# A change to a kernel

A Trainium2 kernel in raw Bass. Each change is traced through the code before it is run; then its result is given, and at the end why.

## The inputs

From the reference program:

~~~python
D_MODEL = 1024
BATCH = 1
SEQ = 512
DEPTH = 1
DA_HEADS = 8
DA_HEAD_DIM = 64
DA_V_DIM = 2 * DA_HEAD_DIM
DA_QK_W = DA_HEADS * 2 * DA_HEAD_DIM
DA_V_W = DA_HEADS * DA_V_DIM
Q_BLOCK = 128
DIL_PAIRS = ((128, 1), (512, 4), (2048, 16))
DIL_HEADS_PER_GROUP = 4
DIL_HEADS = DIL_HEADS_PER_GROUP * len(DIL_PAIRS)
DIL_HEAD_DIM = 64
DIL_W = DIL_HEADS * DIL_HEAD_DIM
DIL_OUT_W = DIL_HEADS_PER_GROUP * DIL_HEAD_DIM
N_BRANCH = 2
IN_COLS = 2 * DA_QK_W + DA_V_W + 3 * DIL_W + N_BRANCH * D_MODEL
ROPE_THETA = 500000.0
ROT_DIM = 16
D_FF = 2816
EPS = 1e-6
NEG = -1e30
DEPTH_2 = 2
N_EVEN = (DEPTH_2 + 1) // 2
N_ODD = DEPTH_2 // 2
ROPE_THETA_2 = 10000.0
BLOCK = 128
A_HEADS = 8
A_KV_HEADS = 2
A_GROUP = A_HEADS // A_KV_HEADS
A_HEAD_DIM = D_MODEL // 16
A_WINDOW = 128
A_WIDTH = A_HEADS * A_HEAD_DIM
A_KV_WIDTH = A_KV_HEADS * A_HEAD_DIM
B_WIDTH = D_MODEL // 2
POOL_WINDOWS = (2, 4, 8, 16)
B_GROUPS = len(POOL_WINDOWS)
B_GROUP_DIM = B_WIDTH // B_GROUPS
C_HEADS = 8
def setup_inputs(seed=0):
    out = dict(first_inputs(seed))
    for name, value in second_inputs(seed + 1).items():
        if name != "x":
            out[name + "_2"] = value
    return out
def setup_inputs(seed=0):
    import zlib
    import numpy as np
    out = dict(_drawn_inputs(seed))
    spreads = {}
    factors = {'g_post_ffn2': 3.168,
     'e_norm_mix_2': 6.667,
     'e_sink_2': 8.0,
     'e_pool_scale_2': 7.427,
     'o_norm_mix_2': 3.296,
     'o_g_cq_2': 21.602,
     'o_g_ckv_2': 59.238,
     'o_conv_b_2': 51.587,
     'o_lru_ba_2': 200.0,
     'o_lru_bx_2': 200.0,
     'norm_mlp_2': 9.907,
     'final_norm_2': 23.114}
    for name, (base, spread) in spreads.items():
        noise = np.random.default_rng([zlib.crc32(name.encode()), seed]).standard_normal(out[name].shape)
        drawn = base * np.exp(spread * noise) if base else spread * noise
        out[name] = __import__('jax').numpy.asarray(drawn.astype(out[name].dtype))
    for name, factor in factors.items():
        out[name] = (out[name] * factor).astype(out[name].dtype)
    return out
~~~

## The kernel

This version passes the check below. Parts that the changes do not touch are left out, as marked.

~~~python
import concourse.bass as bass
from concourse import mybir
from contextlib import ExitStack
import numpy as np
S = 512
D = 1024
FF1 = 2816
FF2 = 4096
EPS = 1e-6
NEG = -1e30
COLS = ["g_pre_ffn1:8", "g_post_ffn1:8", "g_pre_mix:8", "g_post_mix:8", "g_pre_ffn2:8", "g_post_ffn2:8",
        "g_subln:1", "e_norm:8", "pool_scale:4", "o_norm:8", "g_cq:2", "g_ckv:1", "conv_w:16", "conv_b:4",
        "ba:8", "bx:8", "lam:8", "norm_mlp:16", "final:8", "sink:8", "inv:1", "sign:1", "lamv:4"]
def col_places():
    at, out = 0, {}
# ... lines 16 to 32 left out
    def add(key, mat, k0, kts, c0, w):
        plan.append((key, mat, k0, kts, c0, w))
    def col(tag, mat, n, kt=8, k_from=0):
# ... lines 36 to 58 left out
    for kind, n in DILATED_ORDER:
# ... lines 60 to 76 left out
    for kind, n in EVEN_ORDER:
# ... lines 78 to 122 left out
        self.i, self.free, self.was = i, (), ()
class Ring:
    def __init__(self, slots, free=()):
# ... lines 126 to 130 left out
        return all(s.free is None for s in self.slots)
    def take(self):
        n = len(self.slots)
        for _ in range(n):
            s = self.slots[self.i % n]
            self.i += 1
            if s.free is not None:
                s.was, s.free = s.free, None
                return s
        raise AssertionError("every buffer is in use")
class Tile:
    def __init__(self, slot, x, m, k0):
        self.slot, self.bank, self.was, self.x, self.m, self.k0, self.end = slot, slot.i, slot.was, x, m, k0, None
    def freed(self, *events):
        self.slot.free = events
def work_order():
# ... lines 147 to 149 left out
    def put(*a):
        steps.append(a)
    bank = [Slot(i) for i in range(8)]
    G, SB, TB, MB = Ring(bank[0:6]), Ring(bank[2:6]), Ring(bank[6:7]), Ring(bank[7:8])
    T, FT, SSR, SMR = Ring(range(4)), Ring(range(2)), Ring(range(1)), Ring(range(8))
    def share_banks(n):
        G.slots = bank[0:n]
    def out_banks(n):
        SB.slots = bank[2:6] if n == 1 else bank[3:5]
        MB.slots = bank[7:8] if n == 1 else [bank[5], bank[7]]
    state = {"split": 0}
    closed = set()
# ... lines 162 to 171 left out
    def opened(key):
        c = CH[key]
        split_while(c + NW)
        assert state["split"] > c, key
        return c
    def feat(keys, x, ring=None, m=128, k_from=0):
        t = Tile((ring or G).take(), x, m, k_from)
        k = k_from
        for ci, key in enumerate(keys):
            c = opened(key)
            kts = plan[c][3]
            last = ci == len(keys) - 1
            if kts > 4:
                put("mm", t, c, 0, 4, k, last)
                yield
                put("mm", t, c, 4, kts, k + 4, last)
            else:
                put("mm", t, c, 0, kts, k, last)
            k += kts
            closed.add(c)
            t.end = ("used", c)
            yield
        return t
# ... lines 195 to 226 left out
    class Sum:
        def __init__(self, norm, ring=None):
            s = (ring or SSR).take()
            self.norm, self.slot, self.first, self.waiting, self.tok = norm, s, True, None, s.was
            self.where = ("ssb" if ring is None else "lt", s.i)
            self.j = 0
            open_sums[norm] = self
        def square(self, src, *after, ring=None, where="tmps"):
            assert not self.waiting
            if self.first:
                q, at = self.slot, self.where
                put("square", (self.norm, self.j), src, at, (*self.slot.was, *after))
                self.tok, self.first = (("sq", (self.norm, self.j)),), False
            else:
                q = (ring or T).take()
                at = (where, q.i)
                put("square", (self.norm, self.j), src, at, (*q.was, *after))
                self.waiting = q, at, (("sq", (self.norm, self.j)),)
            self.j += 1
        def late(self):
            if self.waiting:
                q, at, tok = self.waiting
                self.waiting = None
                key = (self.norm, self.j)
                put("sumsq", key, self.where, at, (*tok, *self.tok))
                self.tok = (("ss", key),)
                q.free = (("ss", key),)
        def add(self, src, *after, ring=None, where="tmps"):
            self.late()
            self.square(src, *after, ring=ring, where=where)
        def terms(self):
            out = [(self.where, self.tok)]
            if self.waiting:
                out.append((self.waiting[1], self.waiting[2]))
            return out
    def sums_taken(norm):
        s = open_sums[norm]
        s.slot.free = (("sums", norm),)
        if s.waiting:
            s.waiting[0].free = (("sums", norm),)
    def rstd_spread(norm, n, ring=None):
# ... lines 268 to 272 left out
        b.free = (("var", norm),)
        b = ring.take()
        put("spread", norm, b.i, b.was, ("sm", q.i))
        q.free = (("spread", norm),)
# ... lines 277 to 280 left out
    def post_norm(s, norm, after, nxt, hfree, natural=False):
# ... lines 282 to 297 left out
        b.free = (("post", (s, 7)),)
# ... lines 299 to 309 left out
        for ks, ns in (((0, 1, 2), range(some)), ((0, 1, 2), range(some, len(keys))), ((3, 4, 5), range(len(keys)))):
# ... lines 311 to 326 left out
        u.free = (("gated", (s, f)),)
        q.free = (("v_lo", (s, f)),)
    def ffn(s, tag, nxt, natural, afree, yfree, extra):
        end = None
        after = [None] * 8
# ... lines 332 to 377 left out
        ang, kq = FT.take(), FT.take()
# ... lines 379 to 390 left out
    def fill(n):
        for _ in range(n):
            if filler["gen"] is None:
                return
            try:
                next(filler["gen"])
            except StopIteration:
                filler["gen"] = None
    def ensure(key):
        while key not in done:
# ... lines 401 to 403 left out
    late = []
    def pipeline(units, n1, n2, ahead=False, tp=2, av=3):
        live = [None] * (av + 1)
        owed = 0.0
        units = list(units)
        def advance(u):
            if u is not None:
                next(u, None)
        for u in units + [None] * av:
            live = [u] + live[:av]
            if ahead:
                advance(live[1])
            advance(live[0])
            owed += n1
            fill(int(owed))
            owed -= int(owed)
            if not ahead:
                advance(live[1])
            advance(live[av])
            for l in list(late):
                try:
                    next(l)
                except StopIteration:
                    late.remove(l)
            advance(live[tp])
            owed += n2
            fill(int(owed))
            owed -= int(owed)
            advance(live[tp])
        for l in late:
            for _ in l:
                pass
        late.clear()
# ... lines 437 to 459 left out
    end = ffn(0, "f1", 1, False, (), (), rotary())
    guard = (end, *x_at[7])
    QK = Ring(range(8), guard)
    EB = Ring(range(6), guard)
# ... lines 464 to 483 left out
    def rope(kind, key, t, after, pool=True):
        r, s = FT.take(), FT.take()
        put("rope", kind, key, t.bank, r.i, s.i, (t.end, *r.was, *s.was, *after), pool)
        name = "roped" if pool else "roped_v"
# ... lines 488 to 499 stand in the diff
        for h in range(8):
            yield from qk_tile(("qa", h, 0))
            yield from qk_tile(("ka", h, 0))
# ... lines 503 to 507 left out
    fill(9)
    heads = {}
    def diff_unit(h, i):
        u = (h, i)
# ... lines 512 to 521 stand in the diff
        put("diff_soft", u, r.i, [e.i for e in es])
        r.free = es[1].free = (("soft", ("diff", u)),)
# ... lines 524 to 559 stand in the diff
    token_major("vd", 0, 4, 512, 0, va_free)
    token_major("vd", 1, 2, 256, 512, va_free)
    def gated_a(n, where, free):
        t = yield from feat([("ga", n, 0)], ("h", 1))
# ... lines 564 to 571 left out
        for kind, n in DILATED_ORDER:
# ... lines 573 to 579 left out
    SB.slots, TB.slots = bank[2:5], bank[5:7]
    def dil_unit(j, i):
        u = (j, i)
        qs = [ensure(("qd", 2 * g + j // 2, 0)) for g in range(3)]
        ks = [ensure(("kd", 2 * g + j // 2, 0)) for g in range(3)]
        e0, r = EB.take(), SMR.take()
# ... lines 586 to 591 left out
        b0.free, b1.free = (("masked", ("dil", u, 0)),), (("masked", ("dil", u, 1)),)
        yield
        put("soft", ("dil", u), ("eb768", e0.i), 768, r.i)
        r.free = (("soft", ("dil", u)),)
        yield
        et = EB.take()
# ... lines 598 to 602 left out
        et.free = (("out", ("dil", u)),)
# ... lines 604 to 607 left out
    pipeline((dil_unit(j, i) for j in range(4) for i in range(4)), 1, 1, True)
    fill(10 ** 6)
    share_banks(6)
    SB.slots, TB.slots = bank[2:6], bank[6:7]
# ... lines 612 to 626 left out
        s2.free = (("merged", n),)
# ... lines 628 to 631 left out
    after = []
# ... lines 633 to 638 left out
    end = t.end
    post_norm(1, ("y", 1), after, 2, (end, h_end))
    end = ffn(2, "f2", 3, True, (end,), (*x_at[7],), iter(()))
# ... lines 642 to 645 left out
        for kind, g in EVEN_ORDER[2:]:
# ... lines 647 to 686 left out
    tb = TB.take()
    put("ev_turn", v.i, tb.i, tb.was, R.norm, R.half, guard)
    v.free = (("ev_turn", 0),)
    tb.free = (("ve", 3),)
# ... lines 691 to 695 left out
        es, r, bs = EB2.take(), SMR.take(), [SB.take(), SB.take()]
# ... lines 697 to 701 left out
        r.free = (("soft", ("even", u)),)
        yield
        et = ET2.take()
# ... lines 705 to 711 left out
        et.free = (("out", ("even", u)),)
# ... lines 713 to 715 left out
    pipeline((even_unit(n, i) for n in range(4) for i in range(4)), 1.6, 0)
# ... lines 717 to 720 left out
    end = residual(4, ("cat", 3), lambda n: [("eo", n, 0)], (end_h,))
# ... lines 722 to 751 left out
    end = mlp(0, 4, end, 5)
# ... lines 753 to 764 left out
    LT = Ring(range(9), (("softplus", 0), *guard))
    def latent(which, ts):
        norm = ("lat", which)
        s, qs = Sum(norm, LT), []
# ... lines 769 to 779 left out
        b.free = (("var", norm),)
# ... lines 781 to 783 left out
        r.free = (("spread", norm),)
# ... lines 785 to 789 left out
        b.free = (("lat_out", (which, len(qs) - 1)),)
# ... lines 791 to 795 left out
        for kk in range(0, 8, 2):
# ... lines 797 to 800 left out
        t.end = ("used", c)
# ... lines 802 to 854 left out
        xc.free = (("lru_ix", (tl, 1)),)
# ... lines 856 to 869 left out
        h0.free = h1.free = xg.free = (("gelu_out", tl),)
        yield
        put("parts", ("cat", 5, 4 + tl), ("lt", q.i), (("gelu_out", tl),), guard)
        q.free = (("p_lo", ("cat", 5, 4 + tl)),)
# ... lines 874 to 893 left out
        g.free = (("vo", tt),)
# ... lines 895 to 899 left out
        tok = rope(("oq", q.i), ("oq", h), t, q.was)
        t.freed(("oq_copy", h), ("shuffled", ("oq", h)))
        q.tok = (("oq_copy", h), tok)
# ... lines 903 to 907 left out
        k.tok = (("ok_copy", h), ("kr_copy", 2))
# ... lines 909 to 915 left out
        qs, ks = ensure(("oq", h)), ensure(("ok", h))
        es, r, b = EB3.take(), SMR.take(), SB.take()
# ... lines 918 to 920 left out
        b.free = (("exp", ("odd", u)),)
        yield
        put("soft", ("odd", u), es.i if isinstance(es.i, tuple) else ("ssb", es.i), S, r.i)
        r.free = (("soft", ("odd", u)),)
        yield
        et = T.take()
# ... lines 927 to 932 left out
        et.free = (("out", ("odd", u)),)
# ... lines 934 to 975 left out
        for _ in old:
            yield
    filler["gen"] = stream_odd()
    pipeline((odd_unit(h, i) for h in range(8) for i in range(4)), 0.9, 0.9, tp=3, av=5)
# ... lines 980 to 983 left out
    end = residual(6, ("cat", 5), lambda n: [("oo", n, 0)], (end_h,), 3)
# ... lines 985 to 992 left out
        self.sem, self.n, self.at = sem, 0, {}
    def up(self, key):
        self.n += 1
        if Mark.counting:
            assert key not in self.at, key
            self.at[key] = self.n
        assert self.at[key] == self.n, key
        return self.sem, 1
    def now(self):
        return self.sem, self.n
# ... lines 1003 to 1007 left out
    def up(self):
        self.n += 1
        return self.sem, 1
    def now(self):
        return self.sem, self.n
# ... lines 1013 to 1015 left out
    def wait_ge(self, sem, n):
        if self.seen.get(id(sem), 0) < n:
            self.seen[id(sem)] = n
            self.engine.wait_ge(sem, n)
class Dry:
    def then_inc(self, sem, n):
        return self
    def wait_ge(self, sem, n):
        pass
# ... lines 1025 to 1028 left out
def program(nc, t):
    f32, f32r, i32 = mybir.dt.float32, mybir.dt.float32r, mybir.dt.int32
    A = mybir.AluOpType
    F = mybir.ActivationFunctionType
    AX = mybir.AxisListType
    MUL, ADD, SUB, MAX, MIN = A.mult, A.add, A.subtract, A.max, A.min
# ... lines 1035 to 1040 left out
    ctx = ExitStack()
    with ctx:
        def sb(name, shape, dt=f32, where=ctx):
            return where.enter_context(nc.sbuf_tensor(name, shape, dt))
        marks = {}
        def mark(name):
            marks[name] = Mark(ctx.enter_context(nc.semaphore("s_" + name)))
            return marks[name]
        def at(event):
            return marks[event[0]][event[1]]
# ... lines 1051 to 1057 left out
        tmps = sb("tmps", [128, 4, S])
        ftmps = sb("ftmps", [128, 2, S])
        ssb = sb("ssb", [128, 1, S])
        rb = sb("rb", [128, S])
        rc = sb("rc", [128, S])
        rs = sb("rs", [128, S])
        ident = sb("ident", [128, 128])
        ones = sb("ones", [128, 128])
        sm = sb("sm", [128, 64])
        dcols = sb("dcols", [128, 32])
# ... lines 1068 to 1074 stand in the diff
                if n:
                    ahl[s] = [sb(tag + "hi", [128, n, S], f32r, ph), sb(tag + "lo", [128, n, S], f32r, ph)]
        mix = ExitStack()
        oahi = sb("oahi", [128, 8, S], f32r, mix)
        oalo = sb("oalo", [128, 8, S], f32r, mix)
        odhi = sb("odhi", [128, 2, S], f32r, mix)
        odlo = sb("odlo", [128, 2, S], f32r, mix)
        mg = sb("mg", [128, 2, S], where=mix)
        with ExitStack() as ph:
            qk = sb("qk", [128, 8, S], where=ph)
# ... lines 1085 to 1090 stand in the diff
        mix.close()
        with ExitStack() as ph:
            chi = sb("chi", [128, 8, S], f32r, ph)
            clo = sb("clo", [128, 8, S], f32r, ph)
# ... lines 1095 to 1120 left out
        va_v = ya[:, :, :].rearrange("p a b -> p (a b)").rearrange("p (t n) -> p t n", t=4)
# ... lines 1122 to 1140 left out
        def DC(j, n=1):
            return dcols[:, j:j + n]
        def SM(i, a, n=1):
            return sm[:, 8 * i + a:8 * i + a + n]
        def gain(s, j):
            return {0: lambda: C("g_pre_ffn1", j), 1: lambda: C("g_pre_mix", j), 2: lambda: C("g_pre_ffn2", j),
                    3: lambda: C("e_norm", j), 4: lambda: C("norm_mlp", j), 5: lambda: C("o_norm", j),
# ... lines 1148 to 1153 stand in the diff
              for n in ("cols", "ident", "pos", "m0", "m12", "c2", "s2", "mw", "icnt", "c3", "s3")}
        ldx = [ctx.enter_context(nc.semaphore(f"s_ld_x{j}")) for j in range(8)]
        s_raw = [ctx.enter_context(nc.semaphore(f"s_raw{i}")) for i in range(NR)]
        s_out = ctx.enter_context(nc.semaphore("s_stored"))
        hi, lo, used = mark("hi"), mark("lo"), mark("used")
        h_hi, h_lo = mark("h_hi"), mark("h_lo")
        sq, ss = mark("sq"), mark("ss")
        sums, spread = mark("sums"), mark("spread")
        var, rstd, rbm = mark("var"), mark("rstd"), mark("rb")
        x_dve, x_pool, x_in = mark("x_dve"), mark("x_pool"), mark("x_in")
        ones_set, dcols_set = mark("ones_set"), mark("dcols_set")
        post, final = mark("post"), mark("final")
        g_scaled, u_scaled, silu, gated = mark("g_scaled"), mark("u_scaled"), mark("silu"), mark("gated")
        v_hi, v_lo = mark("v_hi"), mark("v_lo")
        y0, y1, y_wo = mark("y0"), mark("y1"), mark("y_wo")
        relu, relu_sq = mark("relu"), mark("relu_sq")
# ... lines 1170 to 1180 stand in the diff
        p_hi, p_lo = mark("p_hi"), mark("p_lo")
        ev_in, ev_turn, ve_m = mark("ev_in"), mark("ev_turn"), mark("ve")
        up_zero, w_scaled, w_sum, w_cnt, w_sub, pooled = (mark("up_zero"), mark("w_scaled"), mark("w_sum"), mark("w_cnt"),
# ... lines 1184 to 1194 left out
        chain = Chain(ctx.enter_context(nc.semaphore("s_dve_chain")))
# ... lines 1196 to 1228 left out
        for _, _, _, kts, _, w in plan:
# ... lines 1230 to 1246 left out
        def rope_of(kind):
            if kind[0] == "qk":
                return qk[:, kind[1], :], slice(0, 128), SH8, ("tables", 1)
            if kind[0] == "qe":
                return qe[:, kind[1], :], slice(0, 128), SH16, ("tables", 3)
            return (kr if kind[0] == "kr" else qh[:, kind[1], :])[64:96, :], slice(64, 96), SH16, None
# ... lines 1253 to 1303 left out
        def tensor(pe):
            w = Waits(pe)
            def waits(events):
                for e in events:
                    w.wait_ge(*at(e))
            for k, *a in steps:
# ... lines 1310 to 1385 left out
                elif k == "spread":
# ... lines 1387 to 1393 left out
                    p.then_inc(*spread.up(norm))
                elif k == "lambda":
                    b, was = a
                    w.wait_ge(*lam_in[0])
# ... lines 1398 to 1404 stand in the diff
                        rows = slice(64 * c, 64 * c + 64)
                        waits(bwas[c])
                        pe.matmul(banks[bs[c]][:, :], qk[rows, q, sl], qk[rows, kq, :], start=True,
                                  stop=True).then_inc(*score.up(("diff", u, c)))
                elif k == "dil_score":
                    (j, i), qs, ks, bs, r, e0, qtok, ktok, bwas, rwas, ewas = a
                    u = (j, i)
                    sl, rows = slice(i * 128, i * 128 + 128), slice(64 * (j % 2), 64 * (j % 2) + 64)
                    waits((qtok[0], ktok[0], *bwas[0]))
# ... lines 1414 to 1420 left out
                elif k == "even_score":
# ... lines 1422 to 1425 left out
                    for c in range(2):
                        rows = slice(64 * c, 64 * c + 64)
                        pe.matmul(banks[bs[c]][:, 0:(k1 - k0) * 128], qe[rows, n, sl], qe[rows, 4, k0 * 128:k1 * 128],
                                  start=True, stop=True).then_inc(*score.up(("even", (n, i), c)))
                elif k == "odd_score":
                    (h, i), q, kq, b, r, es, toks, rwas, ewas = a
                    waits(toks)
                    pe.matmul(banks[b][:, :], qh[0:96, q, i * 128:i * 128 + 128], kh[0:96, kq, :], start=True,
                              stop=True).then_inc(*score.up(("odd", (h, i))))
                elif k == "turn":
                    stage, u, c, m, es, tb, et, after, was, ewas = a
# ... lines 1437 to 1439 left out
                    for i in range(m):
                        at0 = block_at(stage, u, c + i)
# ... lines 1442 to 1454 stand in the diff
                    src = et_of("dil", et)
                    w.wait_ge(*turned["dil", (j, i), 0])
# ... lines 1457 to 1510 left out
        def scalar(act):
            w = Waits(act)
            def waits(events):
                for e in events:
                    w.wait_ge(*load_of(e))
            for k, *a in steps:
# ... lines 1517 to 1558 left out
                elif k == "rotary":
                    n, = a
                    if n in (3, 6):
                        dst = rs if n == 3 else rc
                        w.wait_ge(*rot_sin[n])
                        act.activation(dst[:, :], dst[:, :], F.Sin).then_inc(*rot_act.up(n))
                elif k == "lambda":
                    b, was = a
                    w.wait_ge(*lam_mm[0])
                    act.activation(SM(7, 2, 2), banks[b][:, 0:2], F.Exp).then_inc(*lam_exp.up(0))
                elif k == "tm_out":
                    tag, n, tt, b, end, cw, c0, norm, half, guard = a
                    if tt % 2:
                        dst = va_v if tag == "va" else vd_v
                        w.wait_ge(*at(end))
                        w.wait_ge(*rstd[norm])
# ... lines 1575 to 1587 stand in the diff
                    act.activation(e0, e0, F.Exp, bias=SM(r, 1), accum_out=SM(r, 2)).then_inc(*exp.up(("dil", u)))
                elif k == "even_score":
                    (n, i), es, r = a[0:3]
                    wd = (min(i + 2, 4) - max(i - 1, 0)) * 128 + 1
                    w.wait_ge(*maxed["even", (n, i)])
                    for c in range(2):
                        s = eb2[:, es, EW * c:EW * c + wd]
                        act.activation(s, s, F.Exp, bias=SM(r, 2 + c),
                                       accum_out=SM(r, 4 + c)).then_inc(*exp.up(("even", (n, i), c)))
                elif k == "odd_score":
                    u, q, kq, b, r, es, toks, rwas, ewas = a
                    w.wait_ge(*maxed["odd", u])
                    waits(ewas)
                    act.activation(es_of("odd", es), banks[b][:, :], F.Exp, bias=SM(r, 1), scale=SC3,
                                   accum_out=SM(r, 2)).then_inc(*exp.up(("odd", u)))
                elif k == "turn":
                    stage, u, c, m, es, tb, et, after, was, ewas = a
                    w.wait_ge(*turn[stage, u, c])
# ... lines 1606 to 1620 stand in the diff
                    act.activation(buf(where), buf(where), F.Sigmoid).then_inc(*ga_sig.up(n))
                elif k == "gate_b":
                    n, b, s2, after = a
                    w.wait_ge(*gb_scaled[n])
                    act.activation(tmps[:, s2, :], tmps[:, s2, :], F.Sigmoid).then_inc(*gb_sig.up(n))
# ... lines 1626 to 1708 left out
                elif k == "gelu_tanh":
                    tl, xg, q = a
                    w.wait_ge(*gelu_arg[tl])
                    act.activation(buf(("lt", q)), buf(("lt", q)), F.Tanh,
                                   scale=float(np.sqrt(2 / np.pi))).then_inc(*gelu_th.up(tl))
        def vector(dve):
            w = Waits(dve)
            def waits(events):
                for e in events:
                    w.wait_ge(*load_of(e))
            MAGIC = 12582912.0
            TWO_PI = 2 * np.pi
            c1 = 6.28125
            c2 = float(np.float32(np.round((TWO_PI - c1) * 2 ** 20) / 2 ** 20))
# ... lines 1723 to 1728 stand in the diff
                    dve.tensor_scalar(DC(0, 8), C("g_post_ffn1", 0, 8), 0.5, None, MUL)
                    dve.tensor_scalar(DC(8, 8), C("g_post_ffn2", 0, 8), 0.5, None, MUL)
                    dve.tensor_scalar(DC(16), C("g_subln"), 1.0 - 0.2, None, MUL).then_inc(*dcols_set.up(0))
                elif k == "split":
# ... lines 1733 to 1735 left out
                    if c >= NW:
                        w.wait_ge(*used[c - NW])
# ... lines 1738 to 1745 left out
                elif k == "sumsq":
                    key, where, at2, after = a
                    waits(after)
                    dve.tensor_tensor(buf(where), buf(where), buf(at2), ADD).then_inc(*ss.up(key))
                elif k == "rstd":
                    norm, b, q, was, place, n = a
                    v, u, r = SM(q, 0, 4), newt[:, 0:4], col_of(place)
                    w.wait_ge(*sums[norm])
                    waits(was)
                    if last_norm:
                        w.wait_ge(*rstd[last_norm])
# ... lines 1757 to 1773 stand in the diff
                    waits(after)
                    dve.scalar_tensor_tensor(tmps[:, q, :], ya[:, j, :], post_gain(s, j), banks[b][:, :], MUL,
# ... lines 1776 to 1865 left out
                elif k == "rope":
                    kind, key, b, ri, si, after, by_pool = a
                    dst, rows, shuffle, tab = rope_of(kind)
# ... lines 1869 to 1872 left out
                    if kind[0] == "kr":
                        dve.tensor_tensor(dst, src, rb[rows, :], MUL).then_inc(*chain.up())
                        w.wait_ge(*chain.now())
                        src = dst
                    dve.tensor_tensor(r, src, rc[rows, :], MUL).then_inc(*rope_cos.up(key))
                    dve.stream_shuffle(s, src, shuffle).then_inc(*shuffled.up(key))
                    if not by_pool:
                        w.wait_ge(*shuffled[key])
# ... lines 1881 to 1903 stand in the diff
                    (j, i), bs, r, e0 = a[0], a[3], a[4], buf(("eb768", a[5]))
                    u = (j, i)
                    w.wait_ge(*score["dil", u, 0])
                    w.wait_ge(ld["m0"], 16)
                    waits(a[10])
                    dve.scalar_tensor_tensor(e0[:, 0:512], banks[bs[0]][:, :], SC, m0[:, i, :], MUL,
                                             ADD).then_inc(*masked.up(("dil", u, 0)))
                    w.wait_ge(*score["dil", u, 1])
# ... lines 1912 to 1944 left out
                elif k == "odd_score":
                    u, q, kq2, b, r, es, toks, rwas, ewas = a
                    w.wait_ge(*score["odd", u])
                    waits(rwas)
                    dve.tensor_reduce(SM(r, 0), banks[b][:, :], AX.X, MAX).then_inc(*chain.up())
                    w.wait_ge(*chain.now())
                    dve.tensor_scalar(SM(r, 1), SM(r, 0), -SC3, None, MUL).then_inc(*maxed.up(("odd", u)))
                elif k == "soft":
                    u, where, wd, r = a
                    es = buf(where)[:, 0:wd]
                    w.wait_ge(*exp[u])
# ... lines 1956 to 1970 stand in the diff
                    waits(after)
                    dve.tensor_tensor(buf(where), banks[b][:, :], rb[:, :], MUL).then_inc(*ga_scaled.up(n))
# ... lines 1973 to 2124 left out
        def gpsimd(pool):
            w = Waits(pool)
            def waits(events):
                for e in events:
                    w.wait_ge(*load_of(e))
            for k, *a in steps:
# ... lines 2131 to 2148 left out
                elif k == "rope":
                    kind, key, b, ri, si, after, by_pool = a
                    if by_pool:
                        dst, rows, _, tab = rope_of(kind)
# ... lines 2153 to 2158 left out
                        w.wait_ge(*before.now())
                        pool.tensor_tensor(s, s, rs[rows, :], MUL).then_inc(*rope_sin.up(key))
                        before = rope_sin
                        w.wait_ge(*rope_sin[key])
                        w.wait_ge(*rope_cos[key])
                        waits(after)
# ... lines 2165 to 2170 stand in the diff
                    w.wait_ge(*pa_gated[n])
                    w.wait_ge(*before.now())
                    pool.tensor_tensor(buf(where), buf(where), tmps[:, s2, :], ADD).then_inc(*merged.up(n))
                    before = merged
                elif k == "even_in":
                    waits(a[0])
                    w.wait_ge(*before.now())
# ... lines 2178 to 2180 left out
                    before = up_zero
# ... lines 2182 to 2219 left out
        chain.n = 0
# ... lines 2221 to 2239 left out
    tok = r.reshape(-1)
# ... lines 2241 to 2276 left out
    at = 0
# ... lines 2278 to 2313 left out
    at = 0
    for _, mat, k0, kts, c0, n in plan:
# ... lines 2316 to 2320 left out
    def put(name, vecs):
        a, n = places[name]
        flat = np.asarray(vecs).reshape(n, 128).T
        cols[:, a:a + n] = flat
# ... lines 2325 to 2360 left out
~~~

## The check

Each version is built for the chip and then run in the instruction-level simulator with its race detector on. The run must end, and the outputs must be finite and agree with the reference within bounds. A version can fail by a data race, a semaphore race, a deadlock, NaN or inf, wrong values, a read of memory that it has not written, or a refusal by the build. The simulator fills memory that was never written with NaN and refuses most reads of bytes that still belong to an earlier tile.

## Change 1, to the kernel above

~~~diff
--- before.py
+++ after.py
@@ -488,12 +488,25 @@
         r.free = s.free = ((name, key),)
         t.freed(("shuffled", key))
         return (name, key)
+    def rope_copied(kind, key, t, after):
+        r, s = FT.take(), FT.take()
+        put("rope_copied", kind, key, t.bank, r.i, s.i, (t.end, *r.was, *s.was), after)
+        r.free = s.free = (("roped", key),)
+        t.freed(("rope_in", key))
+        return ("roped", key)
     def qk_tile(key):
         while QK.full():
             yield
         q = QK.take()
-        t = yield from feat([key], ("h", 1))
-        q.tok = rope(("qk", q.i), key, t, q.was)
+        t = Tile(G.take(), ("h", 1), 128, 0)
+        c = opened(key)
+        for kk in range(0, 8, 2):
+            put("mm", t, c, kk, kk + 2, kk, True)
+            if kk < 6:
+                yield
+        closed.add(c)
+        t.end = ("used", c)
+        q.tok = rope_copied(("qk", q.i), key, t, q.was)
         done[key] = q
         yield
     def stream_diff():
@@ -512,10 +525,11 @@
         qs, ks = ensure(("qa", h, 0)), ensure(("ka", h, 0))
         es, r = [EB.take(), EB.take()], SMR.take()
         bs = [SB.take(), SB.take()]
-        put("diff_score", u, qs.i, ks.i, [b.i for b in bs], r.i, [e.i for e in es],
-            (qs.tok, ks.tok), [b.was for b in bs], r.was, [e.was for e in es])
+        put("diff_score", u, qs.i, ks.i, [b.i for b in bs], r.i, (qs.tok, ks.tok), [b.was for b in bs], r.was)
         if i == 3:
             qs.free = ks.free = (("score", ("diff", u, 1)),)
+        yield
+        put("diff_exp", u, [b.i for b in bs], r.i, [e.i for e in es], [e.was for e in es])
         for c in range(2):
             bs[c].free = (("exp", ("diff", u, c)),)
         yield
@@ -524,36 +538,42 @@
         yield
         et = T.take()
         yield from turn("diff", u, es[0], 4, et, (("soft", ("diff", u)),))
-        yield
         if i == 0:
-            heads[h] = MB.take()
-        out = heads[h]
-        put("diff_out", u, et.i, out.i, out.was)
+            heads[h] = MB.take(), T.take()
+        out, o = heads[h]
+        put("diff_out", u, et.i, out.i, out.was, o.i, o.was)
         et.free = (("out", ("diff", u)),)
         if i == 3:
-            late.append(subln(h, out))
-    def subln(h, out):
-        o = T.take()
-        put("subln_in", h, out.i, o.i, o.was)
-        out.free = (("sub_in", h),)
-        s = Sum(("sub", h))
-        s.add(("tmps", o.i), ("sub_in", h))
-        yield
-        norm = ("sub", h)
-        b, q = G.take(), SMR.take()
-        put("sums", norm, b.i, b.was)
-        put("rstd", norm, b.i, q.i, q.was, ("sm", q.i), 128)
-        sums_taken(norm)
-        b.free = (("var", norm),)
-        yield
-        b = G.take()
-        put("spread", norm, b.i, b.was, ("sm", q.i))
-        q.free = (("spread", norm),)
-        put("subln_out", h, b.i, o.i)
-        b.free = (("sub_scaled", h),)
-        o.free = (("oa_lo", h),)
-    pipeline((diff_unit(h, i) for h in range(8) for i in range(4)), 1, 1, av=4)
+            out.free = (("sub_in", u),)
+            late.append(subln(h, o))
+    def subln(h, o):
+        put("sub_root", h)
+        yield
+        put("sub_scale", h, o.i)
+        tb = TB.take()
+        put("sub_turn", h, o.i, tb.i, tb.was)
+        tb.free = (("oa_lo", h),)
+        o.free = (("sub_turn", h),)
+        yield
+    def after_heads():
+        for l in list(late):
+            if next(l, 0) == 0:
+                late.remove(l)
+    last, owed = None, 0.0
+    for unit in [diff_unit(h, i) for h in range(8) for i in range(4)] + [None]:
+        for l, fills in ((unit, 1.2), (unit, 0), (last, 1.2), (last, 0), (unit, 0)):
+            if l:
+                next(l, None)
+            owed += fills
+            fill(int(owed))
+            owed -= int(owed)
+        after_heads()
+        last = unit
     fill(10 ** 6)
+    for l in late:
+        for _ in l:
+            pass
+    late.clear()
     va_free = (("out", ("diff", (7, 3))),)
     share_banks(6)
     EB = Ring(range(4), va_free)
@@ -1068,7 +1088,8 @@
         cols = sb("cols", [128, 160])
         rcs = sb("rcs", [128, 8])
         newt = sb("newt", [128, 8])
-        banks = [ctx.enter_context(nc.psum_tensor(f"bank{i}", [128, 512], f32)) for i in range(8)]
+        bank = ctx.enter_context(nc.psum_tensor("bank", [128, 8, 512], f32))
+        banks = [bank[:, i, :] for i in range(8)]
         ahl = {}
         for s, tag, n in ((0, "f1a", 11), (1, "", 0), (2, "f2a", 11)):
             with ExitStack() as ph:
@@ -1085,6 +1106,8 @@
             m0 = sb("m0", [128, 4, S], where=ph)
             eb = sb("eb", [128, 3072], where=ph)
             m12 = sb("m12", [128, 256], where=ph)
+            hc = sb("hc", [128, 40], where=ph)
+            junk = sb("junk", [128, 128], where=ph)
         with ExitStack() as ph:
             mhi = sb("mhi", [128, 8, S], f32r, ph)
             mlo = sb("mlo", [128, 8, S], f32r, ph)
@@ -1148,6 +1171,9 @@
                     6: lambda: C("norm_mlp", 8 + j)}[s]()
         def post_gain(s, j):
             return {0: lambda: DC(j), 1: lambda: C("g_post_mix", j), 2: lambda: DC(8 + j)}[s]()
+        def HC(h, name, i=0, n=4):
+            at0 = 20 * (h % 2) + 4 * ("sum", "sq", "var", "root", "u").index(name) + i
+            return hc[:, at0:at0 + n]
         def col_of(place):
             return rcs[:, 4 * place[1]:4 * place[1] + 4] if place[0] == "col" else SM(place[1], 4, 4)
         ld = {n: ctx.enter_context(nc.semaphore("s_ld_" + n))
@@ -1170,11 +1196,12 @@
         rot_sin, rot, lam_exp, lam_in, lam_mm, lam = (mark("rot_sin"), mark("rot"), mark("lam_exp"), mark("lam_in"),
                                                       mark("lam_mm"), mark("lam"))
         tm_act, tm_dve, tables = mark("tm_act"), mark("tm_dve"), mark("tables")
-        shuffled, rope_cos, rope_sin = mark("shuffled"), mark("rope_cos"), mark("rope_sin")
+        rope_in, shuffled, rope_cos, rope_sin = mark("rope_in"), mark("shuffled"), mark("rope_cos"), mark("rope_sin")
         roped, roped_v = mark("roped"), mark("roped_v")
         score, masked, maxed, exp, soft = mark("score"), mark("masked"), mark("maxed"), mark("exp"), mark("soft")
         turn, turned, out_mm = mark("turn"), mark("turned"), mark("out")
-        sub_in, sub_scaled, oa_hi, oa_lo = mark("sub_in"), mark("sub_scaled"), mark("oa_hi"), mark("oa_lo")
+        sub_sq, sub_in, sub_root, sub_scaled = mark("sub_sq"), mark("sub_in"), mark("sub_root"), mark("sub_scaled")
+        sub_turn, oa_hi, oa_lo = mark("sub_turn"), mark("oa_hi"), mark("oa_lo")
         ga_scaled, ga_sig, pa_gated = mark("ga_scaled"), mark("ga_sig"), mark("pa_gated")
         gb_scaled, gb_sig, pb_gated, merged = mark("gb_scaled"), mark("gb_sig"), mark("pb_gated"), mark("merged")
         mg_hi, mg_lo = mark("mg_hi"), mark("mg_lo")
@@ -1398,7 +1425,7 @@
                     waits(was)
                     pe.matmul(banks[b][:, 0:2], ones[:, :], SM(7, 0, 2), start=True, stop=True).then_inc(*lam_mm.up(0))
                 elif k == "diff_score":
-                    u, q, kq, bs, r, es, toks, bwas, rwas, ewas = a
+                    u, q, kq, bs, r, toks, bwas, rwas = a
                     sl = slice(u[1] * 128, u[1] * 128 + 128)
                     waits(toks)
                     for c in range(2):
@@ -1442,13 +1469,21 @@
                         p = pe.transpose(banks[tb][:, i * 128:i * 128 + 128], src[:, at0:at0 + 128], ident[:, :])
                     p.then_inc(*turn.up((stage, u, c)))
                 elif k == "diff_out":
-                    (h, i), et, ob, was = a
+                    (h, i), et, ob, was, o, owas = a
                     w.wait_ge(*turned["diff", (h, i), 0])
                     waits((("tm_act", ("va", 1, 3)), ("tm_dve", ("va", 1, 2)), *was))
                     for kt in range(4):
-                        p = pe.matmul(banks[ob][:, i * 128:i * 128 + 128], va_v[:, kt, h * 128:h * 128 + 128],
-                                      tmps[:, et, kt * 128:kt * 128 + 128], start=kt == 0, stop=kt == 3)
+                        p = pe.matmul(banks[ob][:, i * 128:i * 128 + 128], tmps[:, et, kt * 128:kt * 128 + 128],
+                                      va_v[:, kt, h * 128:h * 128 + 128], start=kt == 0, stop=kt == 3)
                     p.then_inc(*out_mm.up(("diff", (h, i))))
+                elif k == "sub_turn":
+                    h, o, tb, was = a
+                    waits(was)
+                    for i in range(4):
+                        w.wait_ge(*sub_scaled[h, i])
+                        p = pe.transpose(banks[tb][:, i * 128:i * 128 + 128], tmps[:, o, i * 128:i * 128 + 128],
+                                         ident[:, :])
+                    p.then_inc(*sub_turn.up(h))
                 elif k == "dil_out":
                     (j, i), et, ob, was = a
                     rows, sl = slice(64 * (j % 2), 64 * (j % 2) + 64), slice(i * 128, i * 128 + 128)
@@ -1575,13 +1610,43 @@
                         waits(guard)
                         act.activation(dst[:, tt, c0:c0 + cw], banks[b][:, 0:cw], F.Copy,
                                        scale=rcs[:, 4 * half + tt:4 * half + tt + 1]).then_inc(*tm_act.up((tag, n, tt)))
+                elif k == "rope_copied":
+                    kind, key, b, ri, si, was, after = a
+                    waits(was)
+                    act.activation(ftmps[:, ri, :], banks[b][:, :], F.Copy).then_inc(*rope_in.up(key))
                 elif k == "diff_score":
-                    u, q, kq, bs, r, es, toks, bwas, rwas, ewas = a
+                    pass
+                elif k == "diff_exp":
+                    (h, i), bs, r, es, ewas = a
+                    w.wait_ge(*maxed["diff", (h, i)])
+                    if h > 1:
+                        w.wait_ge(*sub_root[h - 2])
                     for c in range(2):
-                        w.wait_ge(*maxed["diff", u])
                         waits(ewas[c])
                         act.activation(buf(("eb", es[c])), banks[bs[c]][:, :], F.Exp, bias=SM(r, 2 + c), scale=SC,
-                                       accum_out=SM(r, 4 + c)).then_inc(*exp.up(("diff", u, c)))
+                                       accum_out=SM(r, 5) if c else HC(h, "sum", i, 1)).then_inc(
+                                           *exp.up(("diff", (h, i), c)))
+                elif k == "diff_out":
+                    (h, i), et, b, was, o, owas = a
+                    at0 = i * 128
+                    w.wait_ge(*out_mm["diff", (h, i)])
+                    waits(owas)
+                    act.activation(tmps[:, o, at0:at0 + 128], banks[b][:, at0:at0 + 128],
+                                   F.Copy).then_inc(*sub_in.up((h, i)))
+                    act.activation(junk[:, :], banks[b][:, at0:at0 + 128], F.Square,
+                                   accum_out=HC(h, "sq", i, 1)).then_inc(*sub_sq.up((h, i)))
+                elif k == "sub_scale":
+                    h, o = a
+                    w.wait_ge(*sub_root[h])
+                    for i in range(4):
+                        s = tmps[:, o, i * 128:i * 128 + 128]
+                        w.wait_ge(*sub_in[h, i])
+                        act.activation(s, s, F.Copy, scale=HC(h, "root", i, 1)).then_inc(*sub_scaled.up((h, i)))
+                elif k == "sub_turn":
+                    h, o, tb, was = a
+                    w.wait_ge(*sub_turn[h])
+                    w.wait_ge(*dcols_set[0])
+                    act.activation(oahi[:, h, :], banks[tb][:, :], F.Copy, scale=DC(16)).then_inc(*oa_hi.up(h))
                 elif k == "dil_score":
                     u, e0, r = a[0], buf(("eb768", a[5])), a[4]
                     w.wait_ge(*maxed["dil", u])
@@ -1606,15 +1671,6 @@
                     waits(ewas)
                     act.activation(et_of(stage, et)[:, c * 128:(c + m) * 128], banks[tb][:, 0:m * 128],
                                    F.Copy).then_inc(*turned.up((stage, u, c)))
-                elif k == "subln_in":
-                    h, b, o, was = a
-                    w.wait_ge(*out_mm["diff", (h, 3)])
-                    waits(was)
-                    act.activation(tmps[:, o, :], banks[b][:, :], F.Copy).then_inc(*sub_in.up(h))
-                elif k == "subln_out":
-                    h, b, o = a
-                    w.wait_ge(*sub_scaled[h])
-                    act.activation(oahi[:, h, :], tmps[:, o, :], F.Copy).then_inc(*oa_hi.up(h))
                 elif k == "gate_a":
                     n, b, where, after = a
                     w.wait_ge(*ga_scaled[n])
@@ -1723,6 +1779,20 @@
             c3 = float(np.float32(TWO_PI - c1 - c2))
             ang, kq = ftmps[:, 0, :], ftmps[:, 1, :]
             last_norm = None
+            def root(r, v, u):
+                dve.tensor_scalar(r.bitcast(i32), v.bitcast(i32), 1, None, A.arith_shift_right).then_inc(*chain.up())
+                w.wait_ge(*chain.now())
+                dve.tensor_scalar(r.bitcast(i32), r.bitcast(i32), -1.0, 1597463007.0, MUL, ADD).then_inc(*chain.up())
+                for it in range(3):
+                    w.wait_ge(*chain.now())
+                    dve.tensor_tensor(u, r, r, MUL).then_inc(*chain.up())
+                    w.wait_ge(*chain.now())
+                    dve.scalar_tensor_tensor(u, u, -0.5, v, MUL, MUL).then_inc(*chain.up())
+                    w.wait_ge(*chain.now())
+                    p = dve.scalar_tensor_tensor(r, u, 1.5, r, ADD, MUL)
+                    if it < 2:
+                        p.then_inc(*chain.up())
+                return p
             for k, *a in steps:
                 if k == "init":
                     w.wait_ge(ld["cols"], 16)
@@ -1757,17 +1827,18 @@
                     last_norm = norm
                     dve.tensor_scalar(v, banks[b][:, 0:4], 1.0 / n, EPS, MUL, ADD).then_inc(*var.up(norm))
                     w.wait_ge(*var[norm])
-                    dve.tensor_scalar(r.bitcast(i32), v.bitcast(i32), 1, None, A.arith_shift_right).then_inc(*chain.up())
+                    root(r, v, u).then_inc(*rstd.up(norm))
+                elif k == "sub_root":
+                    h, = a
+                    v, u, r = HC(h, "var"), HC(h, "u"), HC(h, "root")
+                    w.wait_ge(*sub_sq[h, 3])
+                    if h > 1:
+                        w.wait_ge(*sub_scaled[h - 2, 3])
+                    dve.scalar_tensor_tensor(u, HC(h, "sum"), EPS, HC(h, "sum"), MUL, MUL).then_inc(*chain.up())
                     w.wait_ge(*chain.now())
-                    dve.tensor_scalar(r.bitcast(i32), r.bitcast(i32), -1.0, 1597463007.0, MUL, ADD).then_inc(*chain.up())
-                    for it in range(3):
-                        w.wait_ge(*chain.now())
-                        dve.tensor_tensor(u, r, r, MUL).then_inc(*chain.up())
-                        w.wait_ge(*chain.now())
-                        dve.scalar_tensor_tensor(u, u, -0.5, v, MUL, MUL).then_inc(*chain.up())
-                        w.wait_ge(*chain.now())
-                        dve.scalar_tensor_tensor(r, u, 1.5, r, ADD, MUL).then_inc(*(rstd.up(norm) if it == 2
-                                                                                    else chain.up()))
+                    dve.scalar_tensor_tensor(v, HC(h, "sq"), 1.0 / 128, u, MUL, ADD).then_inc(*chain.up())
+                    w.wait_ge(*chain.now())
+                    root(r, v, u).then_inc(*sub_root.up(h))
                 elif k == "post":
                     s, j, b, q, after = a
                     w.wait_ge(*dcols_set[0])
@@ -1881,23 +1952,28 @@
                         dve.tensor_tensor(s, s, rs[rows, :], MUL).then_inc(*chain.up())
                         w.wait_ge(*chain.now())
                         dve.tensor_tensor(dst, r, s, ADD).then_inc(*roped_v.up(key))
+                elif k == "rope_copied":
+                    kind, key, b, ri, si, was, after = a
+                    w.wait_ge(*rope_in[key])
+                    waits(was)
+                    dve.stream_shuffle(ftmps[:, si, :], ftmps[:, ri, :], rope_of(kind)[2]).then_inc(*shuffled.up(key))
                 elif k == "diff_score":
-                    u, q, kq2, bs, r, es, toks, bwas, rwas, ewas = a
+                    u, q, kq2, bs, r, toks, bwas, rwas = a
                     waits(rwas)
-                    for c in range(2):
-                        w.wait_ge(*score["diff", u, c])
-                        dve.tensor_reduce(SM(r, c), banks[bs[c]][:, :], AX.X, MAX).then_inc(*chain.up())
+                    w.wait_ge(*score["diff", u, 1])
+                    assert bs[1] == bs[0] + 1
+                    dve.tensor_reduce(SM(r, 0, 2), bank[:, bs[0]:bs[0] + 2, :], AX.X, MAX).then_inc(*chain.up())
                     w.wait_ge(*chain.now())
                     dve.tensor_scalar(SM(r, 2, 2), SM(r, 0, 2), -SC, None, MUL).then_inc(*maxed.up(("diff", u)))
                 elif k == "diff_soft":
                     u, r, es = a
                     e0, e1 = buf(("eb", es[0])), buf(("eb", es[1]))
                     w.wait_ge(*exp["diff", u, 1])
-                    dve.reciprocal(SM(r, 6, 2), SM(r, 4, 2)).then_inc(*chain.up())
+                    dve.reciprocal(SM(r, 6), SM(r, 5)).then_inc(*chain.up())
                     w.wait_ge(*chain.now())
                     w.wait_ge(*lam[0])
-                    dve.tensor_scalar(SM(r, 7), SM(r, 7), DC(17), None, MUL).then_inc(*chain.up())
-                    dve.tensor_scalar(e0, e0, SM(r, 6), None, MUL).then_inc(*chain.up())
+                    dve.scalar_tensor_tensor(SM(r, 7), HC(u[0], "sum", u[1], 1), DC(17), SM(r, 6), MUL,
+                                             MUL).then_inc(*chain.up())
                     w.wait_ge(*chain.now())
                     dve.scalar_tensor_tensor(e0, e1, SM(r, 7), e0, MUL, ADD).then_inc(*soft.up(("diff", u)))
                 elif k == "dil_score":
@@ -1956,15 +2032,11 @@
                     dve.reciprocal(SM(r, 5), SM(r, 2)).then_inc(*chain.up())
                     w.wait_ge(*chain.now())
                     dve.tensor_scalar(es, es, SM(r, 5), None, MUL).then_inc(*soft.up(u))
-                elif k == "subln_out":
-                    h, b, o = a
-                    w.wait_ge(*spread["sub", h])
-                    w.wait_ge(*sub_in[h])
-                    w.wait_ge(*dcols_set[0])
-                    dve.scalar_tensor_tensor(tmps[:, o, :], tmps[:, o, :], DC(16), banks[b][:, :], MUL,
-                                             MUL).then_inc(*sub_scaled.up(h))
+                elif k == "sub_turn":
+                    h, o, tb, was = a
                     w.wait_ge(*oa_hi[h])
-                    dve.tensor_tensor(oalo[:, h, :], tmps[:, o, :], oahi[:, h, :].bitcast(f32), SUB).then_inc(*oa_lo.up(h))
+                    dve.scalar_tensor_tensor(oalo[:, h, :], banks[tb][:, :], DC(16), oahi[:, h, :].bitcast(f32), MUL,
+                                             SUB).then_inc(*oa_lo.up(h))
                 elif k == "gate_a":
                     n, b, where, after = a
                     w.wait_ge(*rbm["h", 1])
@@ -2165,6 +2237,22 @@
                         w.wait_ge(*before.now())
                         pool.tensor_tensor(dst, r, s, ADD).then_inc(*roped.up(key))
                         before = roped
+                elif k == "rope_copied":
+                    kind, key, b, ri, si, was, after = a
+                    dst, rows, _, tab = rope_of(kind)
+                    r, s = ftmps[:, ri, :], ftmps[:, si, :]
+                    w.wait_ge(*shuffled[key])
+                    w.wait_ge(*at(tab))
+                    w.wait_ge(*before.now())
+                    pool.tensor_tensor(s, s, rs[:, :], MUL).then_inc(*rope_sin.up(key))
+                    before = rope_sin
+                    w.wait_ge(*before.now())
+                    pool.tensor_tensor(r, r, rc[:, :], MUL).then_inc(*rope_cos.up(key))
+                    before = rope_cos
+                    w.wait_ge(*rope_cos[key])
+                    waits(after)
+                    pool.tensor_tensor(dst, r, s, ADD).then_inc(*roped.up(key))
+                    before = roped
                 elif k == "merge":
                     n, b, s2, where, after, a_end = a
                     w.wait_ge(*pb_gated[n])
~~~

### Trace

1. Hunks in order.
- `rope_copied` and `qk_tile`: new step, FT slots, G bank, k in four pieces of two.
- `diff_unit`: `diff_exp` split from `diff_score`; `heads[h]` holds an MB bank and a T slot; `subln` rebuilt on `hc`; new issue loop.
- Memory: one `bank` [128, 8, 512] with `banks` as views; `hc` [128, 40], `junk` [128, 128].
- Marks: `rope_in`, `sub_sq`, `sub_root`, `sub_turn` are new; `sub_in` is keyed (h, i), `sub_scaled` (h, i).
- PE: `diff_out` operands swapped; `sub_turn` transposes.
- ACT: copy for rope, `diff_exp`, `diff_out`, `sub_scale`, `sub_turn`.
- DVE: helper `root`, `sub_root`, shuffle, one reduce over two banks, shorter `diff_soft`, `sub_turn`.
- Pool: `rope_copied` products and sum.

2. Is the new algebra the same? `e0 = e1*SM(r,7) + e0` with SM(r,7) = sum0·DC(17)/sum1, so the result is sum0 times the old one. `sub_root` forms `u = sum*EPS*sum`, then `v = sq/128 + u`, and the inverse root cancels sum0 exactly, epsilon included. DC(17) keeps its old role.

3. `diff_out`: stationary `tmps[:, et, kt*128:...]` has keys on partitions and 128 queries as columns; moving is `va_v[:, kt, h*128:...]`. The output is [query, feature] at columns i·128. `root` column i is therefore a per-partition token scale. `sub_turn` transposes each block back to [feature, token], and DC(16) is per feature again. `oalo` subtracts hi from the same scaled bank. Layouts agree.

4. Advances of a unit: score, exp, soft, turn, out. The loop gives `unit` two advances, `last` two, `unit` one. With one yield inside `turn` (its body is left out, but the old schedule's five advances fit this too), iteration u issues score u, exp u, turn u-1, out u-1, soft u. The `None` trip drains (7,3), and `for _ in l` finishes the last `subln`.

5. Could `assert bs[1] == bs[0] + 1` fail? SB is `bank[2:6]`; each unit takes two and frees both on its second advance, before the next unit takes. Takes run 2,3 / 4,5 / 2,3. The reduce input is [128, 2, 512], reduced over the innermost axis into `SM(r, 0, 2)`. The advanced-details page of the Trainium skill says one instruction may read several PSUM banks on trn2. `score[u, 1]` is the later count on one PE mark, so it covers c = 0.

6. Bank 7: `out.free = (("sub_in", u),)`, but the `F.Square` after that copy also reads the bank. Can the next matmul overlap it? PE's `diff_out` for (h+1, 0) first waits `turned["diff", (h+1, 0), 0]`. ACT increments that in the turn of the following iteration, after both the Copy and Square of (h, 3). The Trainium skill's TensorE page calls ACT strict FIFO, so that count comes after the Square. The same holds inside a head: (h, i+1) waits its own `turned`, issued after the Square of (h, i). The unchanged `rope` likewise freed its bank on the later DVE read only. After head 7, the next bank-7 output printed (`dil_out`) also waits a later ACT `turned`. So the incomplete free event is covered by another wait.

7. `start=kt == 0` clears bits over the whole bank while earlier column groups hold results. Those groups have stopped accumulating and data is not cleared, so nothing is lost.

8. `hc` by parity. `diff_exp` for h = 2 overwrites sum(0) after `w.wait_ge(*sub_root[h - 2])`. Are earlier readers done? `diff_soft` of head 0 fed PE and then `sub_sq[0, 3]`, which `sub_root` waited. "sq" is rewritten later on ACT, after the same wait. "root" is rewritten after `sub_scaled[h - 2, 3]`. Before `sub_root(0)`, four exps wrote sum and four Squares wrote sq; `sub_sq[h, 3]` counts all. var and u are written before being read, with chain waits. No unwritten byte is read.

9. First use of `hc` and `junk`: the first exp waits `ewas[c]`, and EB was built with `guard`. `junk` is written by ACT only and read by nobody, and before each Square ACT waits `out_mm`, which PE raises after waiting a `turned` that ACT counts after the previous Square. `sub_sq[7, 3]` orders the last one.

10. T has 4 slots. At the head boundary o(h), o(h+1) and one et are live: three. o(h) is freed when `sub_turn` is issued. ACT's `diff_out` waits `owas`; `sub_scale` waits `sub_in[h, i]` before its in-place scale; PE waits each `sub_scaled[h, i]`; a later et in that slot waits `("sub_turn", h)`.

11. TB has one slot. `sub_turn` takes it after the unit's advances, waits its `was`, and frees on `oa_lo`. ACT reads the bank, then DVE after `oa_hi`; the next transpose waits `oa_lo`. No two engines overlap there.

12. Rope: ACT waits t.end, r.was and s.was, then copies; DVE waits `rope_in` before shuffling r into s. Pool waits `shuffled`, multiplies s, then r in place, which is safe because the shuffle has finished reading r. It waits `rope_cos[key]`, with `rope_sin` already waited through `before`, then q's `after`. Slots free on `roped`. Pool touches SBUF only, and the bank frees on `rope_in`, after its sole reader.

13. The k pieces: `put("mm", t, c, kk, kk + 2, kk, True)` with `used` as end. The handler is left out; `feat` also passed the same flag to both halves of a chunk. The bank stays taken across the yields, so interleaved groups land elsewhere.

14. Deadlock? Each engine walks one step list, and each new wait names an earlier step, or an earlier engine's part of the same step. `sub_root` is issued after out (h, 3), scale and turn one trip later. `next(l, 0) == 0` removes only finished generators, since a yield gives None.

15. Build: the new tensors are fp32 in SBUF or PSUM, DVE instructions have one PSUM input at most, and views are sliced as `buf(where)[:, 0:wd]` already is. SBUF grows 160 + 512 bytes; the total cannot be formed, nor can the semaphore count, which grows by four.

16. No fault was found. The riskiest access is the Square of bank 7 beyond its free event, closed by `w.wait_ge(*turned["diff", (h, i), 0])`. The remaining risk is an unseen space or semaphore total, and how the detector treats order on the ACT queue. The forecast is a pass.

Verdict before the run: it passes the check (chance of passing: 82 in 100).

### Result

The version deadlocked.

~~~text
DeadlockException: Deadlock detected!
simulate(): machine quiescent with 12 timeline(s) still parked — deadlock:
  Core 0: PL waits for DVE, DVE waits for ACT, ACT waits for PL.
  Core 0: PL is stuck at I-8885 (EventSemaphore, just before kernel.py:2254): s_rope_cos (Sem163) is 1 and must be >= 15. DVE I-6630 (TensorTensor, kernel.py:1948) would add 1, but comes 1027 instructions after I-4801, where DVE is stuck; 40 more instructions would add to it.
  Core 0: DVE is stuck at I-4801 (EventSemaphore, just before kernel.py:1959): s_rope_in (Sem161) is 1 and must be >= 2. ACT I-1428 (Activation, kernel.py:1616) would add 1, but ACT is stuck at it; 26 more instructions would add to it.
  Core 0: ACT is stuck at I-1428 (Activation, kernel.py:1616): s_roped (Sem165) is 0 and must be >= 1. PL I-8886 (TensorTensor, kernel.py:2254) would add 1, but comes 1 instruction after I-8885, where PL is stuck; 38 more instructions would add to it.
  Core 0: PE is stuck at I-11604 (EventSemaphore, just before kernel.py:1434): s_roped (Sem165) is 0 and must be >= 1. PL I-8886 (TensorTensor, kernel.py:2254) would add 1, but comes 1 instruction after I-8885, where PL is stuck; 38 mo
~~~

## Trying a fix

Pool waits before its final sum for `s_rope_cos` to reach 15; the count is 1. `Mark.up` numbers keys by the order in which the engine programs are generated. The messages fit 28 `rope_copied` steps (`s_rope_in`: 1 done, 1 stuck, 26 more) and 42 increments of `s_rope_cos` (1, 1, 40), so 14 belong to DVE's `rope`. DVE's program is counted first, so Pool's first `rope_cos.up(key)` became 15. Those 14 lie 1027 or more instructions beyond DVE's wait for `s_rope_in`; ACT's second copy needs the first `s_roped`, and the ring closes. The new Pool line set it off. A repair can number Pool's product on a mark that only Pool raises. `rope_sin` is such a mark at every printed place and costs no semaphore. No other printed mark is newly split between engines. The PE line is cut.

~~~diff
--- before.py
+++ after.py
@@ -2248,7 +2248,6 @@
                     before = rope_sin
                     w.wait_ge(*before.now())
-                    pool.tensor_tensor(r, r, rc[:, :], MUL).then_inc(*rope_cos.up(key))
-                    before = rope_cos
-                    w.wait_ge(*rope_cos[key])
+                    pool.tensor_tensor(r, r, rc[:, :], MUL).then_inc(*rope_sin.up(("cos", key)))
+                    w.wait_ge(*rope_sin["cos", key])
                     waits(after)
                     pool.tensor_tensor(dst, r, s, ADD).then_inc(*roped.up(key))
~~~

Both Pool products now raise `rope_sin` in Pool's own order, so the sum waits for counts 1 and 2 of the first tile and `roped` follows. `rope_cos` is left to DVE's 14 `rope` steps, numbered from 1. The key `("cos", key)` cannot meet a tile key, and no semaphore or byte is added. The deadlock hid everything after the first tile: the `hc` parity, the `junk` writes, bank 7 and the numbers are untested, which is the main risk. Chance of passing: 77 in 100.

The patched version passed the check.

The pass bears out the split count and shows that the later copied tiles, `hc` and bank 7 hold up in this check; the patched version was not run on a chip. The patch cures the fault, adds no order between engines and gives up no overlap. That DVE's increments are numbered before Pool's is inferred from the 15, since the lines that set the order of the engine programs are left out.

## Why change 1 failed

`Mark.up` gives a key its number from one count for the whole mark (`self.at[key] = self.n`), and a wait asks for that number whichever engine raises it. Before the change the printed increment of `rope_cos` was DVE's alone, so each number followed DVE's order and Pool only waited. A chip would likely hang too (not run): the Trainium skill's page on debugging hangs lists unsatisfiable semaphore waits as a cause.

The trace in hindsight. Step 12 went wrong. It took "It waits `rope_cos[key]`" as a wait for Pool's own product and never worked out the number behind that key. Step 14 then argued that "each new wait names an earlier step", which holds for the event but not for its count on a shared semaphore.

Three printed places show the shared count: `self.at[key] = self.n` in `up`; the DVE line `dve.tensor_tensor(r, src, rc[rows, :], MUL).then_inc(*rope_cos.up(key))`; and the new Pool line ending `.then_inc(*rope_cos.up(key))`. Two engines count on one mark, and `vector` is defined before `gpsimd`, which suggests that DVE's later ropes are numbered first.

By contrast, the printed increments of `rope_sin` and `roped` are all Pool's, which is why the patched version can count both products on `rope_sin`. Step 1 listed the new marks and two rekeyed ones, and passed over this old mark with a new incrementing engine.

To carry over. When a change makes a second engine increment an existing counted semaphore, work out the number each key receives and check that enough increments to reach it can arrive without the wait having passed. Check too that no increment the wait did not count can stand in for one that it did: such an increment is safe when it is ordered after the wait or after the counted ones. A wait that names the right event may still ask for increments that come later on the other engine.
